# A change to a kernel

A Trainium2 kernel in raw Bass. Each change is traced through the code before it is run; then its result is given, and at the end why.

## The inputs

From the reference program:

~~~python
D_MODEL = 1024
BATCH = 1
SEQ = 512
DEPTH = 1
N_MIXERS = 2
RMS_EPS = 1e-6
DN_HEAD_DIM = 128
DN_HEADS = D_MODEL // DN_HEAD_DIM
DN_WIDTH = DN_HEADS * DN_HEAD_DIM
DN_CONV = 4
DN_CHUNK = 64
DN_IN = 4 * DN_WIDTH + 2 * DN_HEADS
SWA_HEAD_DIM = 64
SWA_HEADS = D_MODEL // SWA_HEAD_DIM
SWA_KV_HEADS = SWA_HEADS // 8
SWA_GROUP = SWA_HEADS // SWA_KV_HEADS
SWA_QKV = (SWA_HEADS + 2 * SWA_KV_HEADS) * SWA_HEAD_DIM
WINDOW = 128
SWA_BLOCK = WINDOW
NUM_BUCKETS = 32
MAX_DISTANCE = 128
D_FF = 4 * D_MODEL
N_DN_LAYERS = (DEPTH + N_MIXERS - 1) // N_MIXERS
N_SWA_LAYERS = DEPTH // N_MIXERS
NSA_HEADS = 8
NSA_KV_GROUPS = 2
NSA_HPG = NSA_HEADS // NSA_KV_GROUPS
NSA_HEAD_DIM = 64
NSA_WIDTH = NSA_HEADS * NSA_HEAD_DIM
NSA_KV_WIDTH = NSA_KV_GROUPS * NSA_HEAD_DIM
CMP_BLOCK = 32
CMP_STRIDE = 16
CMP_HIDDEN = 128
SLC_BLOCK = 64
SLC_TOPK = 16
WINDOW_2 = 512
N_BRANCH = 3
FORCED_SCORE = 1.0e4
MLA_HEADS = 8
MLA_NOPE_DIM = 64
MLA_ROPE_DIM = 32
MLA_V_DIM = 64
Q_BLOCK = 128
def setup_inputs(seed=0):
    out = dict(first_inputs(seed))
    for name, value in second_inputs(seed + 1).items():
        if name != "x":
            out[name + "_2"] = value
    return out
def setup_inputs(seed=0):
    import zlib
    import numpy as np
    out = dict(_drawn_inputs(seed))
    spreads = {}
    factors = {'norm_mix': 2.87,
     'norm_mlp': 3.322,
     'norm_final': 3.005,
     'dn_norm_w': 4.762,
     'ada_b_2': 8.0,
     'norm_g_2': 8.0,
     'cmp_pos_2': 8.0,
     'cmp_k_w1_2': 7.184,
     'cmp_k_w2_2': 6.742,
     'q_norm_g_2': 8.0,
     'w_q_up_2': 3.256,
     'kv_norm_g_2': 8.0,
     'final_norm_g_2': 2.818}
    for name, (base, spread) in spreads.items():
        noise = np.random.default_rng([zlib.crc32(name.encode()), seed]).standard_normal(out[name].shape)
        drawn = base * np.exp(spread * noise) if base else spread * noise
        out[name] = __import__('jax').numpy.asarray(drawn.astype(out[name].dtype))
    for name, factor in factors.items():
        out[name] = (out[name] * factor).astype(out[name].dtype)
    return out
~~~

## The kernel

This version passes the check below. Parts that the changes do not touch are left out, as marked.

~~~python
from contextlib import ExitStack
import numpy as np
import concourse.bass as bass
from concourse import mybir
P = 128
D = 1024
T = 512
KT = D // P
CH = T // P
H = 8
FF = 4 * D
QUARTERS = FF // D
EPS = 1e-6
F_INV, F_Q, F_R, F_W, F_C0, F_C = 7, 4, 4, 11, 6, 4
RING = 4
NEG = -1e30
BA_LEAD = 96
# ... lines 18 to 20 left out
U_TWO = U_MLP + 2 * KT * QUARTERS
QH, DK = 8, 64
MN, MR = 64, 32
MD = MN + MR
CMP_BLOCK, CMP_STRIDE, CMP_HID = 32, 16, 128
# ... lines 26 to 35 left out
TWO = ["kc", "vc", "gate", "vs", "vw", "q0", "q1", "q2", "q3", "ks", "kw", "cq0", "cq1", "ckv", "kr"]
# ... lines 37 to 43 left out
LEVELS = [1, 2, 4, 8, 16, 32, 64]
NL = len(LEVELS)
def side_by_side(parts):
    cols, at, blocks = {}, 0, []
    for name, block in parts.items():
        cols[name] = (at, at + block.shape[1])
# ... lines 50 to 52 left out
def shape_constants():
# ... lines 54 to 63 left out
    parts["eps"] = np.tile(np.array([[EPS, 4 * EPS]]), (P, 1))
    return side_by_side(parts)
def shape_constants_2():
# ... lines 67 to 80 left out
    for name, first, width in (("freq", 0, 64), ("freq_m", 64, 32)):
        half = width // 2
        inv = np.float32(10000.0) ** (-np.arange(half, dtype=np.float32) / np.float32(half))
# ... lines 84 to 90 stand in the diff
    VEC_AT[_name] = NVEC
    NVEC += _rows
def build(nc, A, out, const_cols, const2_cols):
# ... lines 94 to 96 left out
    with ctx:
# ... lines 98 to 100 left out
        def sb(name, shape, dt=F32):
            o = place[0]
            place[0] += ((int(np.prod(shape[1:])) * 4 + 31) // 32) * 32
            return at(name, shape, dt, o)
        def sem(name):
            return ctx.enter_context(nc.semaphore(name))
        xT = sb("xT", [P, KT, T])
        hhi = sb("hhi", [P, KT, T], F32R)
        hlo = sb("hlo", [P, KT, T], F32R)
        stage = sb("stage", [P, RING, KT, P])
        whi = sb("whi", [P, RING, KT, P], F32R)
# ... lines 112 to 114 left out
        const = sb("const", [P, nconst])
        K = {n: const[:, a:b] for n, (a, b) in const_cols.items()}
# ... lines 117 to 119 left out
        V = {n: vec[:, VEC_AT[n]:VEC_AT[n] + r] for n, r in VEC_ROWS.items()}
# ... lines 121 to 131 left out
        qT = [sb(f"qT{b}", [P, T]) for b in range(2)]
        kT = [sb(f"kT{b}", [P, T]) for b in range(2)]
        vT = sb("vT", [P, T])
        zs = sb("zs", [P, T])
        acc = sb("acc", [P, T])
# ... lines 137 to 142 left out
        cols = [sb(f"cols{b}", [P, 12, CH]) for b in range(2)]
# ... lines 144 to 235 left out
        y = sb("y", [P, CH, D])
        assert place[0] <= small
# ... lines 238 to 247 stand in the diff
        dtb = sb("dtb", [P, 2, H])
        assert place[0] <= scratch
# ... lines 250 to 256 stand in the diff
            mod_c mod_in mod_done c2_in pos_in cpos_in w2_in wv_in act_steps dve_steps pool_steps pe_steps
            e_sq e_add z_th z_done xa_done q_staged at_s at_max at_neg at_exp at_t at_tev at_o at_inv
            at_coef at_done p_ps p_ev p_rot p_cos p_sin p_q w_ps w_ev mlp_relu mlp_f mlp_hi mlp_lo v_ps v_ev
# ... lines 260 to 265 stand in the diff
        STEPS = {
            "pe": ["modulation", "square sums", "positions turned"]
                  + ["aux gate", "aux vs", "aux vw", "aux q0", "hidden k", "aux q1", "aux q2", "hidden v", "aux q3",
                     "aux ks", "second layer", "aux kw", "rotate kc", "block scores", "sum cq", "aux kr", "sum ckv",
# ... lines 270 to 308 left out
        def known(x, v):
            return isinstance(x, int) and x == v
        w_in_T = A["dn_w_in"][0].rearrange("(k p) c -> p k c", p=P)
# ... lines 312 to 314 left out
        FN = 4 * D
        BA_N = BA_LEAD + 16
# ... lines 317 to 339 left out
            return 2 + i % 3
        block = ctx.enter_context(nc.Block())
# ... lines 342 to 350 stand in the diff
                    src = src.rearrange("a c -> (a c)")
                sp.dma_start(rows[VEC_AT[name]:VEC_AT[name] + r, 0, :],
                             src.rearrange("(r p) -> r p", p=P)).then_inc(s["vec_in"], 16)
            for tap in range(4):
                sp.dma_start(rows[tap * 24:(tap + 1) * 24, 1, :],
# ... lines 356 to 368 stand in the diff
                    load(h * 4 + 4 + j, j, w_in_T[:, :, bass.ds((h + ahead) * P + sec * D, P)])
            load(DN_UNITS - 1, (DN_UNITS - 1) % RING, w_in_T[:, :, 3 * D + 7 * P:4 * D])
            for m in range(KT):
                load(U_OUT + m, (U_OUT + m) % RING, w_out_T[:, :, m * P:(m + 1) * P])
            sp.wait_ge(s["w_used"], U_OUT + 1)
            ada_T = A["ada_w_2"][0].rearrange("(k p) c -> p k c", p=P)
            def mod_rows(kk):
                sp.wait_ge(s["mod_done"], kk * 3 + 3)
# ... lines 377 to 389 left out
            for a, name in enumerate(TWO):
                n = U_TWO + a
                if name[0] == "q":
                    m = int(name[1])
                    sp.wait_ge(s["w_lo"], n - RING + 1)
                    for half in range(2):
                        c = m * DK + half * 4 * DK
                        sp.dma_start(stage[:, n % RING, :, half * DK:(half + 1) * DK], w_in2_T[:, :, c:c + DK])\
                            .then_inc(w_in[n % RING], 16)
# ... lines 399 to 401 left out
                if a == RING - 1:
                    sp.wait_ge(s["w_used"], U_TWO)
                    sp.dma_start(const2[:, :], A["consts2"]).then_inc(s["c2_in"], 16)
                    sp.dma_start(pos_i[:, :], A["positions_2"].broadcast_to([P, T])).then_inc(s["pos_in"], 16)
                    for half in range(2):
                        sp.dma_start(cpos[0:CMP_BLOCK, half * DK:(half + 1) * DK], A["cmp_pos_2"][0]).then_inc(s["cpos_in"], 16)
                    for n, name in enumerate(("k", "k", "v")):
                        sp.dma_start(w2c[:, n], A[f"cmp_{name}_w2_2"][0]).then_inc(s["w2_in"], 16)
                if a == 6:
                    after(sp, "dve", f"x normed {KT - 1}")
                    for w, name1 in enumerate(("k", "v")):
                        for half in range(2):
                            sp.dma_start(w1[w][half * DK:(half + 1) * DK],
                                         A[f"cmp_{name1}_w1_2"][0].rearrange("(l d) h -> d l h", d=DK)).then_inc(w1_in[w], 16)
# ... lines 416 to 421 left out
            sp.dma_start(wv[:, :, :], kv_up[:, :, MN:]).then_inc(s["wv_in"], 16)
            def latent_weights(h, par, wait=True):
                if wait:
                    sp.wait_ge(s["p_ps"], h - 1)
                sp.dma_start(wq[:, par], q_up[bass.ds(h, 1)].rearrange("h p k c -> p (h k) c")).then_inc(wq_in[par], 16)
                sp.dma_start(wk[:, par], k_up[bass.ds(h, 1), :, 0:MN].rearrange("h r c -> r (h c)")).then_inc(wq_in[par], 16)
# ... lines 428 to 441 left out
            for half in range(2):
                after(sp, "act", f"out rows {half * 4 + 3}")
                for c in range(CH):
                    sp.dma_start(out[c * P:(c + 1) * P, half * 512:(half + 1) * 512],
                                 y[:, c, half * 512:(half + 1) * 512]).then_inc(s["out_done"], 16)
            sp.wait_ge(s["out_done"], 16 * 2 * CH)
        @block.scalar
        def _(act):
            def split_hi(n, slot, cols=P, halves=0, ks=KT):
                if isinstance(n, int) and n >= U_TWO + TWO.index("q0"):
                    halves = 16
                act.wait_ge(w_in[slot], (n - slot) * (16 // RING) + 16 + halves)
# ... lines 454 to 488 stand in the diff
                act.activation(th[:, :], acc[:, :], ACT.Tanh, scale=0.5).then_inc(s["tanh"], 1)
            def squares(h, w, src):
                act.wait_ge(s["seq_ready"], h * 3 + w + 1)
# ... lines 492 to 506 stand in the diff
            act.activation(gtmp[:, 0], batok[:, :, 0:H], ACT.Tanh, scale=0.5).then_inc(s["gate_act"], 1)
            act.wait_ge(s["gate_dve"], 2)
# ... lines 509 to 521 stand in the diff
                    act.wait_ge(s["attn_ready"], h) if w else act.wait_ge(s["low_ready"], h * 4)
                act.activation((dec, decT)[w][:, :, :], ps[:, 4 + w, :].rearrange("p (c i) -> p c i", c=CH), ACT.Exp)\
                    .then_inc(s["dexp"], 1)
            def norm_roots(h, col):
                act.wait_ge(s["norm_dve"], h * 5 + 2)
                act.activation(col[:, 2:4, :], col[:, 0:2, :], ACT.Sqrt).then_inc(s["norm_act"], 1)
# ... lines 528 to 531 left out
            def out_hi(h):
                act.wait_ge(s["g_f"], h + 1)
                act.activation(ahi[0][:, bass.ds(h, 1), :], gf[:, :].unsqueeze(1), ACT.Copy).then_inc(s["g_hi"], 1)
            def level(h, li):
# ... lines 536 to 538 left out
                lv = LEVELS[li]
# ... lines 540 to 542 left out
            def head(h, par, last):
# ... lines 544 to 565 left out
                for c in range(CH):
                    act.wait_ge(s["v_ps"], h * 4 + c + 1)
                    act.activation(vnew[:, c, :], ps[:, 3, 0:P], ACT.Copy).then_inc(s["v_ev"], 1)
                    if c:
# ... lines 570 to 572 left out
                        act.activation(o1[:, :], ps[:, 3, P:2 * P], ACT.Copy,
                                       scale=gates[:, bass.ds(h, 1), 1, c]).then_inc(s["o1_ev"], 1)
# ... lines 575 to 588 left out
                act.wait_ge(s["w_used"], zn + 1)
                act.activation(th[:, :], ps[:, 0, :], ACT.Tanh, scale=0.5).then_inc(s["ztanh"], 1)
                if last:
                    split_hi(DN_UNITS + 3, (DN_UNITS + 3) % RING)
# ... lines 593 to 599 stand in the diff
                head(j * 2 + 2, 0, False)
            head(H - 1, 1, True)
            out_root(H - 1, cols[1])
# ... lines 603 to 620 stand in the diff
                def hidden_hi(m):
                    act.wait_ge(s["mlp_f"], q * KT + m + 1)
                    act.activation(ahi[par][:, m], af[:, m % 2], ACT.Copy).then_inc(s["mlp_hi"], 1)
                for m in range(KT):
                    act.wait_ge(s["w_used"], n0 + m + 1)
# ... lines 626 to 649 left out
            for a, name in enumerate(TWO):
                act.wait_ge(s["w_used"], U_TWO + a + 1)
                src = ps[:, (U_TWO + a) % 2, :]
                if name in ("kc", "vc"):
                    dst = (kcT, vcT)[a][:, :]
                elif name[0] == "c":
                    dst = cn[:, a - TWO.index("cq0")]
                else:
# ... lines 658 to 660 left out
                    dst = raw[:, x % 3]
# ... lines 662 to 689 left out
            def soft(i, n, exp_scale, keys, bank):
# ... lines 691 to 694 left out
                act.activation(prob[:, i % 2, 0:keys], ps[:, bank, 0:keys], ACT.Exp, scale=exp_scale,
                               bias=aneg[:, i % 2:i % 2 + 1], accum_out=asum[:, i % 2:i % 2 + 1]).then_inc(s["at_exp"], 1)
# ... lines 697 to 708 left out
            with act.Fori(0, 2) as j:
# ... lines 710 to 713 left out
                def between(i):
                    if i % 8 == 1 and i > 1:
# ... lines 716 to 719 left out
                        act.activation(zth[:, :], ps[:, u % 2, :], ACT.Tanh, scale=0.5).then_inc(s["z_th"], 1)
# ... lines 721 to 729 left out
            with act.Fori(0, 2) as j:
                def projected(hh):
# ... lines 732 to 735 left out
                    act.activation(km[0:MN, hh % 2], ps[0:MN, turn_bank("k", hh), :], ACT.Copy).then_inc(s["p_ev"], 1)
# ... lines 737 to 754 left out
            done(act.activation(ors[:, :], ps[:, 2, :], ACT.Sqrt, bias=K["eps"][:, 0:1]), "out root")
            for k in range(KT):
                after(act, "pe", f"back {k}")
                done(act.activation(y[:, :, k * P:(k + 1) * P], ps[:, 4 + k % 2, :].rearrange("p (c i) -> p c i", c=CH),
                                    ACT.Copy), f"out rows {k}")
        @block.gpsimd
        def _(pool):
            def split_lo(n, slot, cols=P, ks=KT):
# ... lines 763 to 781 stand in the diff
                else:
                    pool.wait_ge(s["dps"], h * 2 + w)
                pool.tensor_tensor(gd[:, :, :], bc_mid(K[("after", "upto")[w]], CH), bc(gcol[:, :], P), ALU.mult)\
# ... lines 785 to 800 left out
            def head(h, par, last):
# ... lines 802 to 805 left out
                if not last:
# ... lines 807 to 810 left out
                    split_lo(h * 4 + 9, 1)
                    split_lo(h * 4 + 10, 2)
                else:
                    split_lo(DN_UNITS + 3, (DN_UNITS + 3) % RING)
# ... lines 815 to 820 stand in the diff
                head(j * 2 + 2, 0, False)
            head(H - 1, 1, True)
# ... lines 823 to 829 stand in the diff
                for m in range(KT):
                    split_lo(n0 + RING + m, (U_MLP + m) % RING)
                    pool.wait_ge(s["mlp_hi"], q * KT + m + 1)
                    pool.tensor_tensor(alo[par][:, m], af[:, m % 2], ahi[par][:, m], ALU.subtract)\
# ... lines 834 to 864 left out
            with pool.Fori(0, 2) as j:
                for hh in range(4):
# ... lines 867 to 871 left out
                    if hh:
                        split_lo(j * 4 + U_OUT2 + RING + hh - 1, hh - 1, ks=KH)
                split_lo(j * 4 + U_OUT2 + RING + 3, 3, ks=KH)
            for k in range(KH, KT):
                mix_low(k)
            for m in range(KT - RING):
# ... lines 878 to 914 stand in the diff
                .then_inc(s["ba_col"], 1)
# ... lines 916 to 926 left out
            dve.scalar_tensor_tensor(out=glog[:, :, :], in0=gtmp[:, 3], scalar=-1.0, in1=bc_mid(dtb[:, 1, :], CH),
# ... lines 928 to 934 stand in the diff
                dve.wait_ge(s["ss_ps"], h + 1)
                dve.tensor_scalar(col[:, 0:2, :], ps[:, 4, 0:8].rearrange("p (w c) -> p w c", w=2), 4 * EPS, None,
                                  ALU.add).then_inc(s["norm_dve"], 1)
                dve.wait_ge(s["norm_dve"], h * 5 + 1)
                dve.reciprocal(col[:, 0:2, :], col[:, 0:2, :]).then_inc(s["norm_dve"], 1)
# ... lines 940 to 952 left out
            def level(h, li, invT):
                lv = LEVELS[li]
# ... lines 955 to 958 left out
                dve.tensor_tensor(odd, odd, r[:, 0], ALU.subtract).then_inc(s["inv_ready"], 1)
                if li < NL - 1:
                    dve.tensor_tensor(even, even, r[:, 1], ALU.subtract).then_inc(s["inv_ready"], 1)
# ... lines 962 to 970 left out
            def out_scale(h, col):
                dve.wait_ge(s["o_act"], h + 1)
                dve.reciprocal(col[:, 10, :], col[:, 9, :]).then_inc(s["o_stat"], 1)
# ... lines 974 to 994 left out
            def head(h, par, last):
# ... lines 996 to 998 left out
                dve.tensor_tensor(inv[:, :, :], bc_mid(K["ident"], CH), lev[:, 0], ALU.subtract)\
                    .then_inc(s["inv_ready"], 1)
                dve.wait_ge(s["inv_ps"], h + 1)
                dve.tensor_tensor(invT[:, :, :], bc_mid(K["ident"], CH),
                                  ps[:, 4, :].rearrange("p (c i) -> p c i", c=CH), ALU.subtract)\
# ... lines 1004 to 1069 left out
                if not last:
                    norms(h + 1, cols[1 - par])
                    lower(h + 1, cols[1 - par])
                dve.wait_ge(s["ztanh"], h + 1)
                if not first:
                    dve.wait_ge(s["g_f"], h)
                dve.scalar_tensor_tensor(out=zs[:, :], in0=th[:, :], scalar=1.0, in1=ps[:, 0, :],
# ... lines 1077 to 1082 stand in the diff
            with dve.Fori(0, H // 2 - 1) as j:
                head(j * 2 + 1, 1, False)
                head(j * 2 + 2, 0, False)
            head(H - 1, 1, True)
            out_stats(H - 1, cols[1])
# ... lines 1088 to 1090 left out
            for m in range(KT):
                dve.wait_ge(s["w_used"], U_OUT + m + 1)
                dve.tensor_tensor(xT[:, m], xT[:, m], ps[:, (U_OUT + m) % 2, :], ALU.add).then_inc(s["res"], 1)
                if m == 0:
                    dve.wait_ge(s["mod_c"], 1)
                    dve.scalar_tensor_tensor(out=cact[:, :], in0=cact[:, :], scalar=1.0, in1=V["c_2"],
# ... lines 1097 to 1108 stand in the diff
                if j == 0:
                    dve.wait_ge(s["mod_c"], 2)
                    dve.wait_ge(s["mod_in"], kk * 16 + 16)
                dve.wait_ge(s["mod_done"], kk * 3 + j + 1)
                cut = slice(j * D, (j + 1) * D)
                dve.scalar_tensor_tensor(out=mod_acc[:, cut], in0=mod_w[:, cut], scalar=cact[:, bass.ds(kk, 1)],
                                         in1=mod_acc[:, cut], op0=ALU.mult, op1=ALU.add).then_inc(s["mod_done"], 1)
            def quarter(q, par):
# ... lines 1117 to 1124 left out
                for m in range(KT):
                    dve.wait_ge(s["w_used"], n0 + KT + m + 1)
                    dve.tensor_tensor(xT[:, m], xT[:, m], ps[:, (U_MLP + m) % 2, :], ALU.add).then_inc(s["res"], 1)
# ... lines 1128 to 1145 left out
            done(dve.scalar_tensor_tensor(out=mod[:, 3 * KT:4 * KT], in0=mod[:, KT:2 * KT], scalar=1.0, in1=V["norm_g_2"],
                                          op0=ALU.add, op1=ALU.mult), "mod gain 1")
            after(dve, "dve", "mod gain 1")
            done(dve.tensor_tensor(mod[:, 3 * KT:4 * KT], mod[:, 3 * KT:4 * KT], V["norm_final"], ALU.mult), "mod gain 2")
# ... lines 1150 to 1172 left out
                done(dve.scalar_tensor_tensor(out=xT[:, k], in0=xT[:, k], scalar=V["norm_final"][:, k:k + 1],
                                              in1=rr1[:, :], op0=ALU.mult, op1=ALU.mult), f"x normed {k}")
            dve.wait_ge(s["c2_in"], 16)
            dve.tensor_copy(identb[:, :], K["ident"])
# ... lines 1177 to 1201 left out
            def window(w, src):
# ... lines 1203 to 1205 left out
                for g in range(2):
                    for half in range(2):
                        r, cut = slice(g * DK, (g + 1) * DK), slice(half * CMP_STRIDE, (half + 1) * CMP_STRIDE)
# ... lines 1209 to 1364 left out
            with dve.Fori(0, 2) as j:
# ... lines 1366 to 1374 left out
                def between_m(i):
                    if i % 4 == 2 and i < 12:
                        rotate(i // 4 + 1)
                    if i % 4 == 1 and i < 16:
                        u = i // 4
                        dve.wait_ge(s["w_used"], j * 4 + U_OUT2 + u + 1)
# ... lines 1381 to 1391 left out
            for m in range(KT):
                dve.wait_ge(s["w_used"], U_OUT2 + KT + m + 1)
# ... lines 1394 to 1401 left out
                done(dve.scalar_tensor_tensor(out=onorm[:, k % 2], in0=xT[:, k], scalar=V["final_norm_g_2"][:, k:k + 1],
                                              in1=orr[:, :], op0=ALU.mult, op1=ALU.mult), f"y {k}")
        @block.tensor
        def _(pe):
            def unit_parts(n, slot, hi, lo, width=P, ready=None, ks=range(KT)):
                pe.wait_ge(s["w_lo"], n + 1)
                bank = ps[0:width, slot % 2, :]
                todo = [(k, w, x) for k in ks for w, x in ((whi, hi), (whi, lo), (wlo, hi))]
                for i, (k, w, x) in enumerate(todo):
                    if ready is not None and i % 3 == 0:
                        ready(k)
                    mm = pe.matmul(bank, w[:, slot, k - ks[0], 0:width], x[:, k], start=(i == 0), stop=(i == len(todo) - 1))
                    if i == len(todo) - 1:
                        mm.then_inc(s["w_used"], 1)
                    yield
# ... lines 1417 to 1450 stand in the diff
                mm = pe.matmul(ps[:, 4, 32 * n:32 * n + 32], K[m], g2, start=True, stop=True)
            mm.then_inc(s["gate_ps"], 1)
            def chunk(t, c):
                return t[:, c * P:(c + 1) * P]
            def decay_sums(h, w):
                pe.wait_ge(s["dz_in"], h * 2 + w + 1)
                if w == 0:
                    pe.wait_ge(s["gate_ready"], 4) if known(h, 0) else pe.wait_ge(s["inv_ready"], h * 13)
# ... lines 1459 to 1488 left out
            def head(h, par, last):
# ... lines 1490 to 1502 left out
                stream = fillers()
# ... lines 1504 to 1514 left out
                for li in range(1, NL):
                    lv = LEVELS[li]
                    pe.wait_ge(s["lev_ready"], h * 7 + li + 1)
                    pe.wait_ge(s["inv_ready"], h * 13 + 2 * li)
                    def half(t, odd):
# ... lines 1520 to 1582 left out
                    if c < 3:
                        fill(F_C)
# ... lines 1585 to 1592 stand in the diff
                head(j * 2 + 1, 1, False)
# ... lines 1594 to 1601 stand in the diff
            for m in range(KT):
                if m >= 2:
                    pe.wait_ge(s["res"], m - 1)
# ... lines 1605 to 1618 stand in the diff
                    unit(n0 + KT + m, (U_MLP + m) % RING, ahi[par], alo[par],
                         ready=(lambda k: pe.wait_ge(s["mlp_lo"], q * KT + k + 1)) if m == 0 else None)
# ... lines 1621 to 1631 left out
            def aux(name):
# ... lines 1633 to 1638 left out
                bank, src = ps[:, 2 + x % 2, :], raw[:, x % 3]
# ... lines 1640 to 1788 left out
            with pe.Fori(0, 2) as j:
                def out_units():
                    for u in range(4):
                        if u >= 2:
                            pe.wait_ge(s["xa_done"], j * 4 + u - 1)
                        yield from unit_parts(j * 4 + U_OUT2 + u, u, hhi, hlo, ks=range(KH),
                                              ready=(lambda k: after(pe, "pool", f"mix low {k}")) if u == 0 else None)
# ... lines 1796 to 1826 left out
                stream = out_units()
# ... lines 1828 to 1844 left out
            for m in range(KT):
                if m >= 2:
                    after(pe, "dve", f"x {m - 2}")
                unit(U_OUT2 + KT + m, m % RING, hhi, hlo, ks=range(KH, KT),
                     ready=(lambda k: after(pe, "pool", f"mix low {k}")) if m == 0 else None)
# ... lines 1850 to 1866 left out
def kernel(**inputs):
# ... lines 1868 to 1870 left out
    arrays, A = {}, {}
    def give(name, a):
        arrays[name] = a
        A[name] = nc.dram_tensor(name, a.shape, mybir.dt.from_np(a.dtype), kind="ExternalInput").ap()
    for name in _INS:
        give(name, np.ascontiguousarray(inputs[name]))
    consts, cols = shape_constants()
# ... lines 1878 to 1884 left out
~~~

## The check

Each version is built for the chip and then run in the instruction-level simulator with its race detector on. The run must end, and the outputs must be finite and agree with the reference within bounds. A version can fail by a data race, a semaphore race, a deadlock, NaN or inf, wrong values, a read of memory that it has not written, or a refusal by the build. The simulator fills memory that was never written with NaN and refuses most reads of bytes that still belong to an earlier tile.

## Change 1, to the kernel above

~~~diff
--- before.py
+++ after.py
@@ -84,7 +84,7 @@
         f = np.array([inv[(p - first) % width % half] if first <= p < (P if first == 0 else 96) else 0.0 for p in range(P)])
         parts[name] = f[:, None]
     return side_by_side(parts)
-VEC_ROWS = {"norm_mix": KT, "norm_mlp": KT, "norm_final": KT, "norm_g_2": KT, "final_norm_g_2": KT,
+VEC_ROWS = {"norm_mlp": KT, "norm_final": KT, "norm_g_2": KT, "final_norm_g_2": KT,
             "ada_b_2": 3 * KT, "q_norm_g_2": 2, "kv_norm_g_2": 1, "dn_norm_w": 1, "c_2": KT}
 VEC_AT, NVEC = {}, 0
 for _name, _rows in VEC_ROWS.items():
@@ -238,10 +238,11 @@
         place[0] = act_at
         xn = sb("xn", [P, CH, D])
         rows = sb("rows", [P, 2, P])
-        sqn = sb("sqn", [P, 2, T])
-        rs = sb("rs", [P, T])
-        rr = sb("rr", [P, T])
-        hf = sb("hf", [P, 2, T])
+        gbc = sb("gbc", [P, D])
+        xr = sb("xr", [P, 2, D])
+        epsc, rootc = sb("epsc", [P, 1]), sb("rootc", [P, 1])
+        msq = sb("msq", [P, CH])
+        rtok = sb("rtok", [P, 2, CH])
         ba = sb("ba", [P, T])
         batok = sb("batok", [P, CH, 16])
         gtmp = sb("gtmp", [P, 4, CH, H])
@@ -250,7 +251,7 @@
         ps = ctx.enter_context(nc.psum_tensor("ps", [P, 8, T], F32))
         U = [ps[:, 0, :], ps[:, 1, :]]
         s = {}
-        for name in """const_in x_in vec_in vec_tr vec_col xtr xev out_done w_hi w_lo w_used n_sq n_stat n_sqrt n_rstd
+        for name in """ident_in const_in gbc_in eps_set x_sq x_rms x_inv x_nrm h_tr h_hi h_lo xev_d xev_a vec_in vec_tr vec_col xtr out_done w_hi w_lo w_used n_sq n_stat n_sqrt n_rstd
             n_h n_hi n_lo ba_ev ba_tr ba_col gate_in gate_act gate_dve gate_ps gate_ready half_ready conv0
             conv1 tanh seq_ready ztanh z_ready dz_in g_col dps dexp dmask sqs ss_ps norm_dve norm_act kk_ps
             kn_ps low_ready attn_ready kside lev_ready inv_ps inv_ready q_zero q_ps q_ev r_ps vn_ps vb_ready
@@ -260,6 +261,7 @@
             st_ps st_ready o_ps o1_ps o1_ev o_ready o_stat o_act o_scaled o_tr g_f g_hi g_lo res""".split():
             s[name] = sem(name)
         w_in = [sem(f"w_in{r}") for r in range(RING)]
+        x_in = [sem(f"x_in{c}") for c in range(CH)]
         w1_in = [sem(f"w1_in{b}") for b in range(2)]
         wq_in = [sem(f"wq_in{b}") for b in range(2)]
         tiles = range(KT)
@@ -342,9 +344,13 @@
         @block.sync
         def _(sp):
             for c in range(CH):
-                sp.dma_start(xn[:, c, :], A["x"][0, c * P:(c + 1) * P, :]).then_inc(s["x_in"], 16)
-                if c == 0:
-                    sp.dma_start(const[:, :], A["consts"]).then_inc(s["const_in"], 16)
+                sp.dma_start(xn[:, c, :], A["x"][0, c * P:(c + 1) * P, :]).then_inc(x_in[c], 16)
+            def load(n, slot, src, cols=P, ks=KT):
+                if not isinstance(n, int) or n >= RING:
+                    sp.wait_ge(s["w_lo"], n - RING + 1)
+                sp.dma_start(stage[:, slot, 0:ks, 0:cols], src).then_inc(w_in[slot], 16)
+            load(0, 0, w_in_T[:, :, FN - BA_LEAD:FN + 16], BA_N)
+            load(1, 1, w_in_T[:, :, 0:P])
             for name, r in VEC_ROWS.items():
                 src = A[name]
                 if len(src.shape) == 2:
@@ -356,13 +362,8 @@
                              A["dn_conv_w"][0, tap].rearrange("(r p) -> r p", p=P)).then_inc(s["vec_in"], 16)
             sp.dma_start(dtb[:, 0, :], A["dn_dt_bias"].broadcast_to([P, H])).then_inc(s["gate_in"], 16)
             sp.dma_start(dtb[:, 1, :], A["dn_a_log"].broadcast_to([P, H])).then_inc(s["gate_in"], 16)
-            def load(n, slot, src, cols=P, ks=KT):
-                if not isinstance(n, int) or n >= RING:
-                    sp.wait_ge(s["w_lo"], n - RING + 1)
-                sp.dma_start(stage[:, slot, 0:ks, 0:cols], src).then_inc(w_in[slot], 16)
-            load(0, 0, w_in_T[:, :, 0:P])
-            load(1, 1, w_in_T[:, :, D:D + P])
-            load(2, 2, w_in_T[:, :, FN - BA_LEAD:FN + 16], BA_N)
+            sp.dma_start(const[:, P:], A["consts"][:, P:]).then_inc(s["const_in"], 16)
+            load(2, 2, w_in_T[:, :, D:D + P])
             load(3, 3, w_in_T[:, :, 2 * D:2 * D + P])
             with sp.Fori(0, H - 1) as h:
                 for j, (sec, ahead) in enumerate(((Q, 1), (KK_, 1), (ZZ, 0), (VV, 1))):
@@ -454,35 +455,30 @@
                 if not isinstance(n, int) or n >= RING:
                     act.wait_ge(s["w_used"], n - RING + 1)
                 act.activation(whi[:, slot, 0:ks, 0:cols], stage[:, slot, 0:ks, 0:cols], ACT.Copy).then_inc(s["w_hi"], 1)
-            def norm_squares(m, k):
-                if m * KT + k >= 2:
-                    act.wait_ge(s["n_stat"], m * KT + k - 1)
-                act.activation(sqn[:, k % 2], xT[:, k], ACT.Square).then_inc(s["n_sq"], 1)
-            def norm_rest(m):
-                act.wait_ge(s["n_stat"], (m + 1) * KT)
-                act.activation(rs[:, :], ps[:, 2, :], ACT.Sqrt, bias=K["eps"][:, 0:1]).then_inc(s["n_sqrt"], 1)
-            def norm_hi(m):
-                for k in range(KT):
-                    act.wait_ge(s["n_h"], m * KT + k + 1)
-                    act.activation(hhi[:, k], hf[:, k % 2], ACT.Copy).then_inc(s["n_hi"], 1)
-            act.wait_ge(s["const_in"], 16)
-            for k in range(KT):
-                act.wait_ge(s["xtr"], k + 1)
-                act.activation(xT[:, k], ps[:, 3 + k % 4, :], ACT.Copy).then_inc(s["xev"], 1)
-                act.wait_ge(s["xev"], k + 1)
-                norm_squares(0, k)
-            norm_rest(0)
-            split_hi(0, 0)
-            split_hi(1, 1)
-            split_hi(2, 2, BA_N)
-            norm_hi(0)
-            split_hi(3, 3)
+            act.dma_start(const[:, 0:P], A["consts"][:, 0:P]).then_inc(s["ident_in"], 16)
+            act.dma_start(gbc[:, :], A["norm_mix"].broadcast_to([P, D])).then_inc(s["gbc_in"], 16)
+            act.wait_ge(s["eps_set"], 1)
+            act.activation(rootc[:, :], epsc[:, :], ACT.Sqrt)
+            for c in range(CH):
+                act.wait_ge(x_in[c], 16)
+                act.activation(ps[:, 6:8, :], xn[:, c, :].rearrange("p (b n) -> p b n", b=2), ACT.Square,
+                               scale=float(D) ** -0.5, accum_out=msq[:, c:c + 1]).then_inc(s["x_sq"], 1)
+                act.wait_ge(s["x_sq"], c + 1)
+                act.activation(rtok[:, 0, c:c + 1], msq[:, c:c + 1], ACT.Sqrt, bias=epsc[:, :]).then_inc(s["x_rms"], 1)
+            for f in range(2 * CH):
+                c, half = f // 2, f % 2
+                act.wait_ge(s["h_tr"], f + 1)
+                act.activation(hhi[:, half * 4:half * 4 + 4, c * P:(c + 1) * P],
+                               ps[:, 2 + f % 4, :].rearrange("p (k i) -> p k i", k=4), ACT.Copy).then_inc(s["h_hi"], 1)
+            for n in range(1, 4):
+                split_hi(n, n)
             def tap0(h, seq):
                 u = h * 3 + seq
-                act.wait_ge(s["w_used"], h * 4 + (0, 1, 3)[seq] + 1)
+                early = known(h, 0) and seq < 2
+                act.wait_ge(s["w_used"], h * 4 + (0, 1, 3)[seq] + (2 if early else 1))
                 if not known(u, 0):
                     act.wait_ge(s["seq_ready"], u)
-                act.activation(acc[:, :], ps[:, (0, 1, 1)[seq], :], ACT.Copy,
+                act.activation(acc[:, :], ps[:, (1 - seq) if early else (0, 1, 1)[seq], :], ACT.Copy,
                                scale=convw[:, 9 + seq, bass.ds(h, 1)]).then_inc(s["conv0"], 1)
             def seq_tanh(h, seq):
                 act.wait_ge(s["conv1"], (h * 3 + seq) * 3 + 3)
@@ -492,15 +488,6 @@
                 if not known(h, 0):
                     act.wait_ge(s["ss_ps"], h)
                 act.activation(sq[:, w], src[:, :], ACT.Square).then_inc(s["sqs"], 1)
-            act.wait_ge(s["vec_col"], 2)
-            tap0(0, 0)
-            seq_tanh(0, 0)
-            squares(0, 0, qT[0])
-            split_hi(4, 0)
-            tap0(0, 1)
-            seq_tanh(0, 1)
-            squares(0, 1, kT[0])
-            split_hi(5, 1)
             act.wait_ge(s["gate_in"], 32)
             act.activation(dtb[:, 1, :], dtb[:, 1, :], ACT.Exp).then_inc(s["gate_act"], 1)
             act.wait_ge(s["ba_col"], 1)
@@ -509,13 +496,15 @@
             act.activation(gtmp[:, 2], gtmp[:, 2], ACT.Exp, scale=-1.0).then_inc(s["gate_act"], 1)
             act.wait_ge(s["gate_act"], 3)
             act.activation(gtmp[:, 2], gtmp[:, 2], ACT.Ln, bias=1.0).then_inc(s["gate_act"], 1)
+            act.wait_ge(s["vec_col"], 2)
+            tap0(0, 0)
             act.wait_ge(s["gate_ps"], 1)
             for n in range(3):
                 act.activation(gates[:, :, 1 + n, :].rearrange("p h c -> p c h"),
                                ps[:, 4, 32 * n:32 * n + 32].rearrange("p (c h) -> p c h", h=H),
                                ACT.Exp).then_inc(s["gate_ready"], 1)
             act.activation(cact[:, :], V["c_2"], ACT.Tanh, scale=0.5).then_inc(s["mod_c"], 1)
-            split_hi(6, 2)
+            seq_tanh(0, 0)
             def decays(h, w):
                 act.wait_ge(s["dps"], h * 2 + w + 1)
                 if not known(h, 0):
@@ -593,7 +582,17 @@
                 else:
                     split_hi(h * 4 + 10, 2)
             decays(0, 0)
+            squares(0, 0, qT[0])
             decays(0, 1)
+            split_hi(4, 0)
+            tap0(0, 1)
+            for k in range(4, KT):
+                act.wait_ge(s["xtr"], k + 1)
+                act.activation(xT[:, k], ps[:, (2, 3, 6, 7)[k - 4], :], ACT.Copy).then_inc(s["xev_a"], 1)
+            seq_tanh(0, 1)
+            squares(0, 1, kT[0])
+            split_hi(5, 1)
+            split_hi(6, 2)
             head(0, 0, False)
             with act.Fori(0, H // 2 - 1) as j:
                 head(j * 2 + 1, 1, False)
@@ -603,18 +602,18 @@
             out_hi(H - 1)
             def next_hi(n, slot):
                 split_hi(n + RING, slot)
-            def squares1(m, k):
+            def squares1(k):
                 act.wait_ge(s["res"], k + 1)
                 if k >= 2:
-                    act.wait_ge(s["n_stat"], m * KT + k - 1)
+                    act.wait_ge(s["n_stat"], k - 1)
                 act.activation(nsq[:, k % 2], xT[:, k], ACT.Square).then_inc(s["n_sq"], 1)
             for m in range(KT):
                 next_hi(U_OUT + m, (U_OUT + m) % RING)
-                squares1(1, m)
-            act.wait_ge(s["n_stat"], 2 * KT)
+                squares1(m)
+            act.wait_ge(s["n_stat"], KT)
             act.activation(rs1[:, :], ps[:, 2, :], ACT.Sqrt, bias=K["eps"][:, 0:1]).then_inc(s["n_sqrt"], 1)
             for k in range(KT):
-                act.wait_ge(s["n_h"], KT + k + 1)
+                act.wait_ge(s["n_h"], k + 1)
                 act.activation(hhi[:, k], hf1[:, k % 2], ACT.Copy).then_inc(s["n_hi"], 1)
             def quarter(q, par):
                 n0 = U_MLP + q * 16
@@ -763,19 +762,13 @@
                 pool.wait_ge(s["w_hi"], n + 1)
                 pool.tensor_tensor(wlo[:, slot, 0:ks, 0:cols], stage[:, slot, 0:ks, 0:cols], whi[:, slot, 0:ks, 0:cols],
                                    ALU.subtract).then_inc(s["w_lo"], 1)
-            split_lo(0, 0)
-            for k in range(KT):
-                pool.wait_ge(s["n_hi"], k + 1)
-                pool.tensor_tensor(hlo[:, k], hf[:, k % 2], hhi[:, k], ALU.subtract).then_inc(s["n_lo"], 1)
-            split_lo(1, 1)
-            split_lo(2, 2, BA_N)
+            pool.memset(epsc[:, :], EPS).then_inc(s["eps_set"], 1)
             for lv in LEVELS[1:]:
-                if lv == 2:
-                    pool.wait_ge(s["n_stat"], KT)
                 pool.memset(qlev[lv][:, :, :], 0.0).then_inc(s["q_zero"], 1)
-            split_lo(3, 3)
-            for n in range(4, 7):
-                split_lo(n, n % RING)
+            pool.wait_ge(w_in[0], 16)
+            pool.tensor_copy(whi[:, 0, :, 0:BA_N], stage[:, 0, :, 0:BA_N]).then_inc(s["w_hi"], 1)
+            for n in range(4):
+                split_lo(n, n, BA_N if n == 0 else P)
             def decay_sums(h, w):
                 if w == 0:
                     pool.wait_ge(s["g_col"], h + 1)
@@ -815,6 +808,8 @@
             decay_sums(0, 0)
             decay_sums(0, 1)
             decay_mask(0)
+            for n in range(4, 7):
+                split_lo(n, n % RING)
             head(0, 0, False)
             with pool.Fori(0, H // 2 - 1) as j:
                 head(j * 2 + 1, 1, False)
@@ -823,7 +818,7 @@
             for m in range(KT):
                 split_lo(U_OUT + RING + m, (U_OUT + m) % RING)
             for k in range(KT):
-                pool.wait_ge(s["n_hi"], KT + k + 1)
+                pool.wait_ge(s["n_hi"], k + 1)
                 pool.tensor_tensor(hlo[:, k], hf1[:, k % 2], hhi[:, k], ALU.subtract).then_inc(s["n_lo"], 1)
             def quarter(q, par):
                 n0 = U_MLP + q * 16
@@ -878,37 +873,50 @@
                 split_lo(U_OUT2 + KT + m + RING, m % RING, ks=KH)
         @block.vector
         def _(dve):
+            def x_normed(c):
+                if c >= 2:
+                    dve.wait_ge(s["h_tr"], (c - 1) * 2)
+                dve.wait_ge(s["x_rms"], c + 1)
+                dve.reciprocal(rtok[:, 1, c:c + 1], rtok[:, 0, c:c + 1]).then_inc(s["x_inv"], 1)
+                dve.wait_ge(s["x_inv"], c + 1)
+                dve.scalar_tensor_tensor(out=xr[:, c % 2], in0=xn[:, c, :], scalar=rtok[:, 1, c:c + 1], in1=gbc[:, :],
+                                         op0=ALU.mult, op1=ALU.mult).then_inc(s["x_nrm"], 1)
+            def h_low(f):
+                c, half = f // 2, f % 2
+                cut = (slice(0, P), slice(half * 4, half * 4 + 4), slice(c * P, (c + 1) * P))
+                dve.wait_ge(s["h_hi"], f + 1)
+                dve.tensor_tensor(hlo[cut], ps[:, 2 + f % 4, :].rearrange("p (k i) -> p k i", k=4), hhi[cut], ALU.subtract)\
+                    .then_inc(s["h_lo"], 1)
+            dve.wait_ge(s["gbc_in"], 16)
+            x_normed(0)
+            x_normed(1)
+            for c in range(CH):
+                for half in range(2):
+                    h_low(c * 2 + half)
+                if c < 2:
+                    x_normed(c + 2)
             dve.wait_ge(s["vec_tr"], 1)
             dve.tensor_copy(vec[:, :], ps[:, 7, 0:NVEC]).then_inc(s["vec_col"], 1)
             dve.tensor_copy(convw[:, :, :], ps[:, 7, P:P + 96].rearrange("p (a h) -> p a h", h=H))\
                 .then_inc(s["vec_col"], 1)
             dve.wait_ge(s["vec_col"], 2)
             dve.tensor_scalar(V["dn_norm_w"], V["dn_norm_w"], 0.5, None, ALU.mult).then_inc(s["half_ready"], 1)
-            def norm(m, gain):
-                dve.wait_ge(s["n_sqrt"], m + 1)
-                dve.reciprocal(rr[:, :], rs[:, :]).then_inc(s["n_rstd"], 1)
-                dve.wait_ge(s["n_rstd"], m + 1)
-                for k in range(KT):
-                    if m * KT + k >= 2:
-                        dve.wait_ge(s["n_lo"], m * KT + k - 1)
-                    dve.scalar_tensor_tensor(out=hf[:, k % 2], in0=xT[:, k], scalar=gain[:, k:k + 1], in1=rr[:, :],
-                                             op0=ALU.mult, op1=ALU.mult).then_inc(s["n_h"], 1)
-            norm(0, V["norm_mix"])
             def tap(h, seq, t):
                 u = h * 3 + seq
                 dve.wait_ge(s["conv0"], u + 1) if t == 1 else dve.wait_ge(s["conv1"], u * 3 + t - 1)
-                dve.scalar_tensor_tensor(out=acc[:, t:T], in0=ps[:, (0, 1, 1)[seq], 0:T - t],
+                early = known(h, 0) and seq < 2
+                dve.scalar_tensor_tensor(out=acc[:, t:T], in0=ps[:, (1 - seq) if early else (0, 1, 1)[seq], 0:T - t],
                                          scalar=convw[:, (3 - t) * 3 + seq, bass.ds(h, 1)], in1=acc[:, t:T],
                                          op0=ALU.mult, op1=ALU.add).then_inc(s["conv1"], 1)
             def silu2(h, seq, dst):
                 dve.wait_ge(s["tanh"], h * 3 + seq + 1)
                 dve.scalar_tensor_tensor(out=dst[:, :], in0=th[:, :], scalar=1.0, in1=acc[:, :],
                                          op0=ALU.add, op1=ALU.mult).then_inc(s["seq_ready"], 1)
-            for seq, dst in ((0, qT[0]), (1, kT[0])):
+            def conv(seq, dst):
                 for t in range(1, 4):
                     tap(0, seq, t)
                 silu2(0, seq, dst)
-            dve.wait_ge(s["w_used"], 3)
+            dve.wait_ge(s["w_used"], 1)
             dve.tensor_copy(ba[BA_LEAD:BA_N, :], ps[BA_LEAD:BA_N, 0, :]).then_inc(s["ba_ev"], 1)
             dve.wait_ge(s["ba_tr"], 1)
             dve.tensor_copy(batok[:, :, :], ps[:, 5, 0:CH * 16].rearrange("p (c n) -> p c n", c=CH))\
@@ -928,7 +936,6 @@
                                      op0=ALU.mult, op1=ALU.mult).then_inc(s["gate_dve"], 1)
             dve.tensor_scalar(gates[:, :, 0, :].rearrange("p h c -> p c h"), gtmp[:, 0], 0.5, 0.5,
                               ALU.mult, ALU.add).then_inc(s["gate_ready"], 1)
-            dve.wait_ge(s["gate_ready"], 4)
             def gate(h, n):
                 return gates[:, bass.ds(h, 1), n, :].rearrange("p a c -> p (a c)")
             def norms(h, col):
@@ -1077,6 +1084,12 @@
                                          op0=ALU.add, op1=ALU.mult).then_inc(s["z_ready"], 1)
             dve.wait_ge(s["gate_dve"], 4)
             decay_col(0)
+            conv(0, qT[0])
+            for k in range(4):
+                dve.wait_ge(s["xtr"], k + 1)
+                dve.tensor_copy(xT[:, k], ps[:, (2, 3, 6, 7)[k], :]).then_inc(s["xev_d"], 1)
+            conv(1, kT[0])
+            dve.wait_ge(s["gate_ready"], 4)
             norms(0, cols[0])
             lower(0, cols[0])
             head(0, 0, False)
@@ -1097,12 +1110,12 @@
                                              op0=ALU.add, op1=ALU.mult).then_inc(s["mod_c"], 1)
                     for j in range(3):
                         dve.memset(mod_acc[:, j * D:(j + 1) * D], 0.0).then_inc(s["mod_done"], 1)
-            dve.wait_ge(s["n_sqrt"], 2)
+            dve.wait_ge(s["n_sqrt"], 1)
             dve.reciprocal(rr1[:, :], rs1[:, :]).then_inc(s["n_rstd"], 1)
-            dve.wait_ge(s["n_rstd"], 2)
+            dve.wait_ge(s["n_rstd"], 1)
             for k in range(KT):
                 if k >= 2:
-                    dve.wait_ge(s["n_lo"], KT + k - 1)
+                    dve.wait_ge(s["n_lo"], k - 1)
                 dve.scalar_tensor_tensor(out=hf1[:, k % 2], in0=xT[:, k], scalar=V["norm_mlp"][:, k:k + 1],
                                          in1=rr1[:, :], op0=ALU.mult, op1=ALU.mult).then_inc(s["n_h"], 1)
             def modulate(kk, j):
@@ -1417,34 +1430,43 @@
             def unit(*a, **kw):
                 for _ in unit_parts(*a, **kw):
                     pass
-            pe.wait_ge(s["const_in"], 16)
             ident = K["ident"]
-            pe.wait_ge(s["x_in"], 16 * CH)
-            for k in range(KT):
+            pe.wait_ge(s["ident_in"], 16)
+            for f in range(2 * CH):
+                c, half = f // 2, f % 2
+                pe.wait_ge(s["x_nrm"], c + 1)
+                if f >= 4:
+                    pe.wait_ge(s["h_lo"], f - 3)
+                for k in range(4):
+                    mm = pe.transpose(ps[:, 2 + f % 4, k * P:(k + 1) * P],
+                                      xr[:, c % 2, (half * 4 + k) * P:(half * 4 + k + 1) * P], ident)
+                mm.then_inc(s["h_tr"], 1)
+            def raw_turn(k):
                 if k >= 4:
-                    pe.wait_ge(s["xev"], k - 3)
+                    pe.wait_ge(s["xev_d"], k - 3)
                 for c in range(CH):
-                    mm = pe.transpose(ps[:, 3 + k % 4, c * P:(c + 1) * P], xn[:, c, k * P:(k + 1) * P], ident)
+                    mm = pe.transpose(ps[:, (2, 3, 6, 7)[k % 4], c * P:(c + 1) * P], xn[:, c, k * P:(k + 1) * P], ident)
                 mm.then_inc(s["xtr"], 1)
-                def stat(k):
-                    pe.wait_ge(s["n_sq"], k + 1)
-                    pe.matmul(ps[:, 2, :], K["mean"], sqn[:, k % 2], start=(k == 0), stop=(k == KT - 1))\
-                        .then_inc(s["n_stat"], 1)
-                if k >= 1:
-                    stat(k - 1)
-            stat(KT - 1)
+            def some(stream, n):
+                for _ in range(n):
+                    next(stream, None)
+            unit(0, 0, hhi, hlo, BA_N, ready=lambda k: pe.wait_ge(s["h_lo"], 7 + k // 4))
             pe.wait_ge(s["vec_in"], 16 * (len(VEC_ROWS) + 4))
+            pe.wait_ge(s["x_sq"], CH)
             pe.transpose(ps[:, 7, 0:NVEC], rows[0:NVEC, 0, :], ident[0:NVEC, 0:NVEC])
             pe.transpose(ps[:, 7, P:P + 96], rows[0:96, 1, :], ident[0:96, 0:96]).then_inc(s["vec_tr"], 1)
-            unit(0, 0, hhi, hlo, ready=lambda k: pe.wait_ge(s["n_lo"], k + 1))
-            unit(1, 1, hhi, hlo)
-            pe.wait_ge(s["conv1"], 3)
-            unit(2, 2, hhi, hlo, BA_N)
+            stream = unit_parts(1, 1, hhi, hlo)
+            some(stream, 6)
             pe.wait_ge(s["ba_ev"], 1)
             for c in range(CH):
                 mm = pe.transpose(ps[:, 5, c * 16:(c + 1) * 16], ba[BA_LEAD:BA_N, c * P:(c + 1) * P],
                                   ident[BA_LEAD:BA_N, BA_LEAD:BA_N])
             mm.then_inc(s["ba_tr"], 1)
+            some(stream, 24)
+            pe.wait_ge(s["vec_col"], 2)
+            for k in range(4):
+                raw_turn(k)
+            pe.wait_ge(s["const_in"], 16)
             pe.wait_ge(s["gate_dve"], 4)
             g2 = glog[:, :, :].rearrange("p c h -> p (c h)")
             for n, m in enumerate(("upto", "after", "ones")):
@@ -1585,8 +1607,15 @@
                 if not last:
                     pair_products(h + 1, qT[1 - par], kT[1 - par])
                 fill(96)
+            stream = unit_parts(2, 2, hhi, hlo)
+            some(stream, 12)
             decay_sums(0, 0)
+            some(stream, 8)
             decay_sums(0, 1)
+            some(stream, 24)
+            for k in range(4, KT):
+                raw_turn(k)
+            pe.wait_ge(s["xev_a"], 4)
             pair_products(0, qT[0], kT[0])
             head(0, 0, False)
             with pe.Fori(0, H // 2 - 1) as j:
@@ -1594,8 +1623,8 @@
                 head(j * 2 + 2, 0, False)
             head(H - 1, 1, True)
             out_turn(H - 1)
-            def stat1(m, k):
-                pe.wait_ge(s["n_sq"], m * KT + k + 1)
+            def stat1(k):
+                pe.wait_ge(s["n_sq"], k + 1)
                 pe.matmul(ps[:, 2, :], K["mean"], nsq[:, k % 2], start=(k == 0), stop=(k == KT - 1))\
                     .then_inc(s["n_stat"], 1)
             pe.wait_ge(s["z_ready"], H)
@@ -1605,14 +1634,14 @@
                 unit(U_OUT + m, (U_OUT + m) % RING, ahi[0], alo[0],
                      ready=(lambda k: pe.wait_ge(s["g_lo"], k + 1)) if m == 0 else None)
                 if m:
-                    stat1(1, m - 1)
-            stat1(1, KT - 1)
+                    stat1(m - 1)
+            stat1(KT - 1)
             def quarter(q, par):
                 n0 = U_MLP + q * 16
                 for m in range(KT):
                     pe.wait_ge(s["mlp_relu"], q * KT + m - 1) if m >= 2 else pe.wait_ge(s["res"], q * KT + KT - 1 + m)
                     unit(n0 + m, (U_MLP + m) % RING, hhi, hlo,
-                         ready=(lambda k: pe.wait_ge(s["n_lo"], KT + k + 1)) if m == 0 else None)
+                         ready=(lambda k: pe.wait_ge(s["n_lo"], k + 1)) if m == 0 else None)
                 for m in range(KT):
                     pe.wait_ge(s["mlp_relu"], q * KT + KT - 1 + m) if m < 2 else \
                         pe.wait_ge(s["res"], KT + q * KT + m - 1)
~~~

### Trace

**Step 1. The hunks in order.**
- `VEC_ROWS` loses `norm_mix`; NVEC falls by 8.
- `sqn`, `rs`, `rr`, `hf` give way to `gbc`, `xr`, `epsc`, `rootc`, `msq`, `rtok`.
- New semaphores appear, with one `x_in` per chunk.
- sync: unit 0 is now the beta/alpha block, 1 is Q, 2 is K, 3 is V. The constants arrive as columns 0:P (scalar queue, `ident_in`) and P: (sync queue, `const_in`).
- scalar: row statistics into `msq`, junk squares into banks 6 and 7, `hhi` from banks 2 to 5, `split_hi` for 1 to 3 only, early taps on swapped banks, `xT` 4 to 7.
- gpsimd: sets `epsc`, zeroes `qlev` without the `n_stat` wait, writes `whi` slot 0 and raises `w_hi`; `split_lo` 4 to 6 come later.
- vector: `x_normed`, `h_low`, convolutions moved, `gate_ready` wait moved, `xT` 0 to 3.
- tensor: transposes of `xr`, raw turns, units as interleaved streams.
- Later hunks rebase `n_*` counts by one norm.

**Step 2. Space.** The removed tiles take 4096 + 2048 + 2048 + 4096 = 12288 bytes. The added ones take 4096 + 8192 + 4·32 = 12416. Growth is 128 bytes against `assert place[0] <= scratch`; both ends are in lines left out, so the total cannot be formed.

**Step 3. Normalisation pipeline.** Scalar, c = 0: waits `x_in[0]`, squares, waits `x_sq` 1, takes the root, `x_rms` 1. `x_normed(2)` waits `h_tr` 2, so frames 0 and 1 have left `xr[0]`. `x_normed(3)` waits 4. PE frame 4 reuses bank 2 and waits `h_lo` 1; frame 7 waits 4. `h_low(f)` waits `h_hi` f+1, so the scalar and vector reads of one bank are ordered. Vector order is normed 0, 1, low 0, 1, normed 2, low 2, 3, normed 3, and no circular wait arises: PE frame 4 needs `x_nrm` 3, which follows low 1. The recurrence runs through.

**Step 4. PSUM banks.** Is bank 7 free for the vector transposes? `pe.wait_ge(s["x_sq"], CH)` orders them after the junk squares. Unit 0's `ready` waits `h_lo` 7 and then 8, so banks 2 to 5 are drained before bank 5 takes the `ba` transposes and bank 4 the gates. Raw turns 0 to 3 use banks 2, 3, 6, 7 after `vec_col` 2; turns 4 to 7 wait `xev_d` 1 to 4, and `xev_a` 4 precedes `pair_products`. Nothing collides.

**Step 5. Early taps.** Q is unit 1: bank 1, `w_used` 2; the tap waits 0+2 and reads bank 1−0. K is unit 2: bank 0, `w_used` 3; the tap waits 1+2 and reads bank 0. V keeps 4 and bank 1. Unit 2 overwrites bank 0 after PE has waited `ba_ev`. The indices agree.

**Step 6. Deadlock.** Scalar reaches `tap0(0, 0)` after the gates; PE finishes unit 1 with `some(stream, 24)`, needing `w_lo` 2 and `ba_ev` only. Vector `conv(0)` then needs `conv0` 1 and `tanh` 1, both issued. `decays(0, 0)` needs `dps` 1, from PE after 12 matmuls of unit 2. `tap0(0, 1)` needs `w_used` 3, after the second decay sum. Turns 4 to 7 need `xev_d`, which vector issues before `conv(1)`. `split_hi(4, 0)` waits `w_in[0]` 32, and that load waits only `w_lo` 1. The printed order runs through.

**Step 7. Who raises `w_hi`?** Earlier, only scalar's `split_hi` did, in unit order. Now gpsimd does so too: `pool.tensor_copy(whi[:, 0, :, 0:BA_N], ...).then_inc(s["w_hi"], 1)`. The next use is `split_lo(0, 0, BA_N)`, with `pool.wait_ge(s["w_hi"], n + 1)`, that is, 1. Can another increment give that 1? Scalar's `split_hi(1, 1)` raises the same semaphore. Before it, scalar waits `eps_set` 1, the four `x_in`, `x_sq`, `h_tr` 1 to 8, and `w_in[1]` 16. `eps_set` is raised before the gpsimd copy. `h_tr` 8 rests on `x_nrm` 4 and `h_lo` 4, which come from vector, scalar and PE. PE's first wait on `w_lo` is in unit 0, after all eight frames. So no chain leads from the gpsimd copy to scalar's increment.

If the load in `w_in[0]` is slow, scalar's increment comes first. Then `w_hi` is 1 while the copy is still running, and the wait of `split_lo(0)` passes. That wait is the guard on reading `whi` slot 0 just written by the copy. The Trainium skill's GPSIMD page says consecutive Pool instructions are no barrier between the cores and that a dependency goes through a completion semaphore; each core here reads its own partitions, so bytes may come out right, but the wait can be met by different increments. Even on usual timing, where the copy is early, nothing in the code orders scalar's increment after that wait.

**Step 8. `split_lo(1)`.** It waits for 2. The copy plus `split_hi(1)` make 2, but so do `split_hi(1)` and `split_hi(2)` with the copy unfinished. The ambiguity goes away only once all have summed.

**Step 9. Constants on gpsimd.** `decay_sums(0, 0)` reads `K["after"]`, in columns past the identity, which the `const_in` DMA writes. In the printed lines gpsimd waits only `g_col` 1 there. Formerly scalar's `const_in` wait reached it through `n_hi`; that wait is removed. PE's `const_in` wait now comes after `ba_tr`, and vector's path to `decay_col(0)` uses `ba_tr`, `gate_act` and `gate_dve`, none of which follow it. The body of `decay_col` is left out; unless it waits on the gates' PSUM sums, no wait on `const_in` stands before this read. This is a second fault, later in the run.

**Step 10. `qlev`.** The removed `n_stat` wait guarded the zeroing. Whether `qlev` shares bytes with `xn` or `gbc` is in lines left out.

**Step 11. Weighing.** The pipeline, banks and waits hold on the printed lines. The `w_hi` fault stands on printed lines alone and is met at gpsimd's first `split_lo`; the constants race is less sure and would come later. The forecast is a semaphore race on `w_hi`, with a data race on `const` as the next most likely report.

Verdict before the run: it fails with a semaphore race (chance of passing: 12 in 100).

### Result

The version failed with a semaphore race.

~~~text
SemaphoreRace: Activation (I-605) increments semaphore 118:w_hi from 1 to 2 and is not ordered after Pool (I-2446)'s wait for it >= 1, which can be met by Pool (I-2444) (incremented it to 1) and also by this update: on hardware the wait may pass after either.
~~~

## Trying a fix

Step 7 found it: Activation's I-605 is `split_hi(1, 1)`, Pool's I-2444 the copy, I-2446 `split_lo(0)`. Scalar must wait for the copy's count before adding its own, which also settles step 8. Step 9's read of `K["after"]` gets a `const_in` wait too.

~~~diff
--- before.py
+++ after.py
@@ -471,4 +471,5 @@
                 act.activation(hhi[:, half * 4:half * 4 + 4, c * P:(c + 1) * P],
                                ps[:, 2 + f % 4, :].rearrange("p (k i) -> p k i", k=4), ACT.Copy).then_inc(s["h_hi"], 1)
+            act.wait_ge(s["w_hi"], 1)
             for n in range(1, 4):
                 split_hi(n, n)
@@ -806,4 +807,5 @@
                 else:
                     split_lo(DN_UNITS + 3, (DN_UNITS + 3) % RING)
+            pool.wait_ge(s["const_in"], 16)
             decay_sums(0, 0)
             decay_sums(0, 1)
~~~

Scalar's increments now follow the gpsimd copy that the first wait counts, so every count of `w_hi` has one meaning. The copy needs only `w_in[0]` 16 and cannot wait on scalar; the `const_in` DMA waits on no gpsimd result after `split_lo`. No count or space total changes. The main remaining risk is a fault in left-out bodies, such as `qlev` sharing bytes or a later ordering. Chance of passing: 70 in 100.

The patched version passed the check.

The run confirms that ordering scalar behind the copy cures the `w_hi` fault; the patched version was not run on a chip. The `const_in` wait rests on a guess at the left-out `decay_col` and may be more order than needed. The patch gives up scalar splitting unit 1 before gpsimd's copy is done. A semaphore of the copy's own, with the later waits on `w_hi` lowered by one, should keep that overlap.

## Why change 1 failed

The rule behind the message, for increments of 1 like these, is this: an increment that a wait did not count must be ordered after that wait or after the increments it counted. Before change 1 every printed `w_hi` increment came from scalar's `split_hi`, in unit order, which protected `n + 1`. Harm on a chip is unclear: copy and subtract start at partition 0, so each core rereads its own partitions. For unit 1, any two increments include `split_hi(1)`.

The trace in hindsight. Step 7 decided it, by following scalar's waits back and by noting that usual timing orders nothing. Recounted: growth of 128 bytes, `h_tr` 8 resting on `x_nrm` 4 and `h_lo` 4, `w_in[0]` at 32; all hold.

One sentence was too strong: step 9's flat "This is a second fault, later in the run". The failing run reported only `w_hi`, and the patched version adds a wait there, so neither run shows a race on `const`. Steps 2 and 10 leaned on left-out lines too; the patched version keeps the same tiles and zeroing and passed. Step 6's "after the gates" holds only for the activations on `dtb` and `gtmp`: the `Exp` writes into `gates` follow `tap0(0, 0)`, which does not alter the step's conclusion.

To carry over. When one unit's producing instruction moves to another engine but still raises the shared counting semaphore, check for each wait on that count whether every increment that it does not count is ordered after it, or after the increments it counted. If neither holds for some increment, the count no longer tells which increments met the wait.
